# A change to a kernel

A Trainium2 kernel in Tile for eight cores. Each change is traced through the code before it is run; then its result is given, and at the end why.

## The inputs

From the reference program:

~~~python
D_MODEL = 1024
BATCH = 1
SEQ = 512
DEPTH = 2
N_MIXERS = 2
N_SUB = 3
D_FF = 2816
MLSTM_HEADS = 8
MLSTM_DQK = D_MODEL // (2 * MLSTM_HEADS)
MLSTM_DV = D_MODEL // MLSTM_HEADS
MLSTM_CHUNK = 64
CONV_WIDTH = 4
MLSTM_QK_COLS = 2 * MLSTM_HEADS * MLSTM_DQK
MLSTM_V_COLS = MLSTM_HEADS * MLSTM_DV
MLSTM_PROJ = MLSTM_QK_COLS + 2 * MLSTM_V_COLS + 2 * MLSTM_HEADS
DIL_GROUPS = ((128, 1), (512, 4), (2048, 16))
N_GROUPS = len(DIL_GROUPS)
ATTN_HEADS = 8
ATTN_HEAD_DIM = D_MODEL // ATTN_HEADS
ATTN_PROJ = N_GROUPS * 3 * ATTN_HEADS * ATTN_HEAD_DIM
ALPHA = (2 * DEPTH) ** 0.25
BETA = (8 * DEPTH) ** -0.25
LN_EPS = 1e-5
RMS_EPS = 1e-6
N_MLSTM_LAYERS = (DEPTH + 1) // 2
N_ATTN_LAYERS = DEPTH // 2
kernel_name = 'hybrid_mlstm_dilated_attn_macaron_deepnorm_adaln'
~~~

The reference program's inputs, by name, type and shape, before any split over the cores:

~~~text
x: bfloat16 [1, 512, 1024]
c: bfloat16 [1, 1024]
ada_w: bfloat16 [2, 1024, 9216]
ada_b: bfloat16 [2, 9216]
ln_g: bfloat16 [2, 3, 1024]
ln_b: bfloat16 [2, 3, 1024]
ffn_w_in: bfloat16 [2, 2, 1024, 5632]
ffn_w_out: bfloat16 [2, 2, 2816, 1024]
mlstm_w_in: bfloat16 [1, 1024, 3088]
mlstm_gate_bias: bfloat16 [1, 16]
mlstm_conv_w: bfloat16 [1, 4, 1024]
mlstm_head_gain: bfloat16 [1, 1024]
mlstm_w_out: bfloat16 [1, 1024, 1024]
attn_w_in: bfloat16 [1, 1024, 9216]
attn_w_out: bfloat16 [1, 1024, 1024]
~~~

## The kernel

This version passes the check below. Parts that the changes do not touch are left out, as marked.

~~~python
import ml_dtypes
import numpy as np
from concourse import bass, mybir
F32 = mybir.dt.float32
BF = mybir.dt.bfloat16
I32 = mybir.dt.int32
OP = mybir.AluOpType
AF = mybir.ActivationFunctionType
AX = mybir.AxisListType
ALPHA = 4.0 ** 0.25
LN_EPS = 1e-5
# ... lines 12 to 17 stand in the diff
        "c": (None, CORES),
        "ada_w": (None, CORES, None),
# ... lines 20 to 24 left out
def _consts():
# ... lines 26 to 28 left out
    utri = (p <= f).astype(np.float32)
    m0 = np.concatenate([np.where(f >= p, 0, NEG), np.where(f <= p, 0, NEG)], 1)
    ms = []
    for d in (4, 16):
        full = np.where((f - p) % d == 0, 0, NEG)
        caus = np.where(((f - p) % d == 0) & (f <= p), 0, NEG)
# ... lines 35 to 41 stand in the diff
        self.free = dict(P=0.0, V=0.0, S=0.0, G=0.0)
        self.limits = {k: [0.0] * v for k, v in limits.items()}
# ... lines 44 to 46 left out
        self.now = 0.0
        self.tset = None
    def spawn(self, gen, ready, prio):
        self.n += 1
# ... lines 51 to 56 stand in the diff
        self.limits[tag].append(self.now)
    def _step(self, task, first=False):
        try:
            task[4] = next(task[0]) if first else task[0].send(self.now)
        except StopIteration:
            return
        self.tasks.append(task)
    def switch(self, req):
# ... lines 65 to 87 stand in the diff
            if req[0] == "wait":
                t[1] = max(t[1], req[1]["t"])
                self.now = t[1]
            elif req[0] == "acq":
                slot = min(self.limits[req[1]])
                self.limits[req[1]].remove(slot)
                t[1] = max(t[1], slot)
                self.now = t[1]
            else:
                st = max(t[1], self.free[req[0][0]])
                en = st + req[1] + self.switch(req)
                if req[0][1:]:
                    self.tset = req[0]
                self.free[req[0][0]] = en
# ... lines 102 to 109 stand in the diff
    out = outs[0]
    GRP = [list(range(8))]
# ... lines 112 to 117 left out
    with tc.sbuf_pool(name="wp", bufs=1) as wp, tc.sbuf_pool(name="sb", bufs=1) as sb, tc.psum_pool(name="ps", bufs=1) as ps:
# ... lines 119 to 128 left out
            return ps.tile([128, 2, 128], F32, name="pA", tag="pA", bufs=3)
        def psB():
            return ps.tile([128, 4, 128], F32, name="pB", tag="pB", bufs=2)
# ... lines 132 to 155 left out
        wi, wo = {}, {}
        def load_ffn(i):
            l, s = divmod(i, 2)
            wi[i] = wp.tile([128, 8, 2, 352], BF, name=f"wi{i}", tag="wi", bufs=2)
            wo[i] = wp.tile([128, 3, 1024], BF, name=f"wo{i}", tag="wo", bufs=2)
# ... lines 161 to 164 left out
            for m in range(3):
                M = 128 if m < 2 else 96
                dma(out=wo[i][0:M, m, :], in_=w2[128 * m:128 * m + M, :])
        wm = wp.tile([128, 8, 386], BF, name="wm")
        wmo = wp.tile([128, 1024], BF, name="wmo")
        brow = wp.tile([1, 2], BF, name="brow")
# ... lines 171 to 176 stand in the diff
        def load_mlstm():
            src = ins["mlstm_w_in"][0].rearrange("(k p) f -> p k f", p=128)
# ... lines 179 to 203 left out
        onesf = wp.tile([128, 128], F32, name="onesf")
# ... lines 205 to 230 left out
        rsb = [[wp.tile([128, 8, 8, 16], BF, name=f"rs{i}_{c}") for c in range(4)] for i in range(2)]
        agb = [[wp.tile([128, 8, 8, 16], BF, name=f"ag{i}_{c}") for c in range(4)] for i in range(2)]
        orecv = [agb[0][c][:].rearrange("p R g r -> p R (g r)") for c in range(4)]
        xr = [[wp.tile([128, 8, 16], F32, name=f"xr{i}_{c}") for c in range(4)] for i in range(2)]
        shared = [t[:] for t in arecv + rsb[0] + rsb[1] + agb[0] + agb[1]]
        def bc(ap):
            return ap.unsqueeze(2).to_broadcast([128, 8, 16])
        def bs(ap):
# ... lines 239 to 245 stand in the diff
        ev_in = {(k, c): EM.event() for k in range(6) for c in range(4)}
        for k in (1, 4):
            ev_in[(k, -1)] = EM.event()
            ev_in[(k, -1)]["t"] = 0.0
        ev_conv, ev_k, ev_v, ev_v4 = ([EM.event() for _ in range(4)] for _ in range(4))
# ... lines 251 to 260 stand in the diff
            nxt = iter(list(cc.sems))
            load_ffn(0)
# ... lines 263 to 275 left out
            def bcast(dst, src, acq, **kw):
                sem = next(nxt)
                inc = cc.remote_dma_broadcast_einops(dst, src, remote_sem=sem, **kw)
                cc.wait_inc(sem, inc, acquire=[acq])
# ... lines 280 to 308 left out
            def t_param():
# ... lines 310 to 317 left out
                EM.fire(ev_par)
                yield ("V", 0.2)
                V.tensor_copy(pcol[:], pp[:, 0:96])
                EM.release("pX")
                yield ("V", 0.2)
                V.tensor_scalar(palpha[:], pcol[:, 0:96], ALPHA, None, op0=OP.mult)
            def t_conv():
                yield ("acq", "pX")
                yield ("P", 0.3)
                pp = psC()
                T.matmul(pp[:, 0:5], lhsT=grow[:], rhs=ident[0:5, 0:5], start=True, stop=True)
                yield ("V", 0.2)
# ... lines 330 to 335 stand in the diff
                yield ("V", 0.4)
                V.tensor_scalar(wmo[:], wmo[:], ccol[:, 4:5], 0.5, op0=OP.mult, op1=OP.mult)
            def t_ada(k):
                yield ("acq", "pX")
                yield ("P", 0.7)
                pa = psS()
                for j in range(24):
                    T.matmul(pa[:, j:j + 1], lhsT=adat[k][:, j, :], rhs=cond[:], start=True, stop=True)
                yield ("V", 0.1)
                asb = sb.tile([128, 24], F32, name="asb", tag="asb", bufs=2)
                V.tensor_copy(asb[:], pa[:, 0:24])
# ... lines 347 to 353 stand in the diff
                m = wp.tile([128, 24], F32, name=f"mod{k}")
                V.tensor_reduce(m[:], arecv[k][:].rearrange("p r f -> p f r"), axis=AX.X, op=OP.add)
                yield ("V", 0.1)
                V.tensor_tensor(m[:], m[:], acol[:, 24 * k:24 * k + 24], op=OP.add)
                yield ("V", 0.1)
                A = wp.tile([128, 8], F32, name=f"A{k}")
                V.tensor_scalar(A[:], m[:, 8:16], 1.0, None, op0=OP.add)
                gt = wp.tile([128, 8], F32, name=f"gt{k}")
                w = 1.0 if k % 3 == 1 else 0.5
                yield ("V", 0.1)
                V.tensor_scalar(gt[:], m[:, 16:24], 1.0, w, op0=OP.add, op1=OP.mult)
                B = m[:, 0:8]
                if k:
                    yield ("V", 0.1)
                    Bt = wp.tile([128, 8], F32, name=f"B{k}")
                    V.tensor_tensor(Bt[:], lnb(k - 1), A[:], op=OP.mult)
                    yield ("V", 0.1)
                    V.tensor_tensor(A[:], lng(k - 1), A[:], op=OP.mult)
                    yield ("V", 0.1)
                    V.tensor_tensor(Bt[:], Bt[:], m[:, 0:8], op=OP.add)
                    B = Bt[:]
                mods[k] = (A[:], B, gt[:])
                EM.fire(ev_m[k])
            def send_h(k, c, h):
# ... lines 378 to 384 stand in the diff
                h1 = sb.tile([128, 8, 16], F32, name="h1", tag="h1", bufs=3)
                yield ("V", 0.21)
                V.tensor_tensor(h1[:], xT[:, :, c, :], bc(A), op=OP.mult)
                h = sb.tile([128, 8, 16], BF, name="h", tag="h", bufs=3)
                yield ("V", 0.21)
                V.tensor_tensor(h[:], h1[:], bc(B), op=OP.add)
                yield ("G", 0.15)
# ... lines 392 to 424 stand in the diff
                yield ("acq", "ffn")
                hT = agb[k % 2][c]
                acts = [None] * 3
                evs = []
                def act(m, M, pa, ev):
                    yield ("Ss", 0.22)
                    sg = sb.tile([128, 128], F32, name="sg", tag="sg", bufs=4)
                    S.activation(sg[0:M, :], pa[0:M, 0, :], AF.Silu)
                    yield ("V", 0.22)
                    a = sb.tile([128, 128], BF, name="act", tag="act", bufs=6)
                    V.tensor_tensor(a[0:M, :], sg[0:M, :], pa[0:M, 1, :], op=OP.mult)
# ... lines 436 to 441 stand in the diff
                    yield ("P", 1.05, 0)
                    pa = psA()
# ... lines 444 to 463 stand in the diff
                for kk in range(8):
                    T.matmul(pv[:, 256:258], lhsT=hc[:, kk, :], rhs=wm[:, kk, 384:386], start=kk == 0, stop=False)
                T.matmul(pv[:, 256:258], lhsT=onesb[0:1, :], rhs=brow[:], start=False, stop=True)
                ev_g, ev_q, ev_so, ev_i, ev_dn = EM.event(), EM.event(), EM.event(), EM.event(), EM.event()
                R = {}
                def vo():
                    yield ("P", 1.05)
                    for kk in range(8):
                        T.matmul(pv[:, 0:256], lhsT=hc[:, kk, :], rhs=wm[:, kk, 128:384], start=kk == 0, stop=kk == 7)
                    yield ("S", 0.2)
                    S.activation(mvR[:, c, 0:128], pv[:, 0:128], AF.Copy)
                    yield ("S", 0.2)
                    so = sb.tile([128, 128], F32, name="so", tag="so", bufs=3)
                    S.activation(so[:], pv[:, 128:256], AF.Tanh, scale=0.5)
                    R["so"] = so
                    EM.release("pX")
                    if c:
                        yield ("wait", ev_v[c - 1])
                    EM.fire(ev_v[c])
                    EM.fire(ev_so)
                def qk():
                    yield ("acq", "pA")
                    yield ("P", 0.55)
                    pa = psA()
                    for kk in range(8):
                        T.matmul(pa[:, 0, :], lhsT=wm[:, kk, 0:128], rhs=hT[:, :, kk, :], start=kk == 0, stop=kk == 7)
                    yield ("S", 0.2)
                    S.activation(qkp[:, 3 + 128 * c:131 + 128 * c], pa[:, 0, :], AF.Copy)
                    if c:
                        yield ("wait", ev_conv[c - 1])
                    EM.fire(ev_conv[c])
                    yield ("P", 0.27)
                    for j in range(4):
                        T.matmul(pa[:, 1, :], lhsT=cdiag[:, j, :], rhs=qkp[:, 128 * c + j:128 * c + j + 128], start=j == 0, stop=j == 3)
                    yield ("S", 0.2)
                    th = sb.tile([128, 128], F32, name="cth", tag="cth", bufs=2)
                    S.activation(th[:], pa[:, 1, :], AF.Tanh, scale=0.5)
                    yield ("V", 0.25)
                    q = sb.tile([64, 128], BF, name="mq", tag="mq", bufs=4)
                    V.scalar_tensor_tensor(q[:], th[0:64, :], 1.0, pa[0:64, 1, :], op0=OP.add, op1=OP.mult)
                    yield ("V", 0.25)
                    V.scalar_tensor_tensor(mkT[:, 128 * c:128 * c + 128], th[64:128, :], 1.0, pa[64:128, 1, :], op0=OP.add, op1=OP.mult)
                    R["q"] = q
                    EM.release("pA")
                    if c:
                        yield ("wait", ev_k[c - 1])
# ... lines 510 to 517 stand in the diff
                    yield ("G", 0.26)
                    li = sb.tile([128, 128], F32, name="li", tag="li", bufs=2)
                    G.tensor_scalar(li[:], onesf[:], gt[:, 0:1], 0.0, op0=OP.mult, op1=OP.add)
                    R["li"] = li
                    EM.fire(ev_i)
                sm = sb.tile([128, 12], F32, name="gsm", tag="gsm", bufs=4)
                f, e, lf = gt[:, 1:2], sm[:, 1:2], sm[:, 5:6]
                e2, pa_, pb_, pd_, mf = (sm[:, i:i + 1] for i in (2, 3, 4, 7, 8))
                c0, c1, c2, c3, c4, c5, c6 = LOG1P
                yield ("V", 0.07)
# ... lines 528 to 534 stand in the diff
                V.tensor_scalar(pd_, e, -c5, -c4, op0=OP.mult, op1=OP.add)
                yield ("V", 0.07, 0)
                V.tensor_scalar(pb_, e, -c3, -c2, op0=OP.mult, op1=OP.add)
                yield ("V", 0.07, 0)
                V.scalar_tensor_tensor(pd_, e2, -c6, pd_, op0=OP.mult, op1=OP.add)
                yield ("V", 0.07, 0)
                V.tensor_scalar(pa_, e, -c1, -c0, op0=OP.mult, op1=OP.add)
# ... lines 542 to 544 left out
                V.tensor_scalar(pd_, pd_, e2, pb_, op0=OP.mult, op1=OP.add)
                yield ("V", 0.07)
# ... lines 547 to 561 stand in the diff
                Mr = sb.tile([128, 128], F32, name="Mr", tag="Mr", bufs=3)
                Cn = wp.tile([128, 2], F32, name=f"carry{c}")
# ... lines 564 to 566 left out
                else:
                    Cp = mst["C"]
                    yield ("V", 0.07)
                    V.tensor_tensor(col[:, 0:1], mst["M"], Cp, op=OP.add)
                    Mp = col[:, 0:1]
                yield ("V", 0.07, 0)
                V.tensor_tensor(sm[:, 6:7], gt[:, 0:1], pf[:, 128:129], op=OP.subtract)
                yield ("V", 0.38)
                V.tensor_tensor_scan(Mr[:], pf[:, 0:128], zrow[:], Mp, op0=OP.max, op1=OP.add)
# ... lines 576 to 583 left out
                if c:
                    yield ("V", 0.07, 0)
                    bias = sb.tile([128, 4], F32, name="mbias", tag="mbias", bufs=4)
                    V.tensor_scalar(bias[:, 0:c], gcol[:, 0:c], Cp, None, op0=OP.add)
                yield ("V", 0.08, 0)
                V.tensor_tensor(gcol[:, c:c + 1], sm[:, 6:7], Cp, op=OP.subtract)
                EM.fire(ev_in[(k, c)])
                def guard():
                    yield ("V", 0.08, 0)
                    V.tensor_scalar(col[:, 4:5], pf[:, 128:129], -2.0, None, op0=OP.mult)
                    EM.release("pX")
                    yield ("V", 0.27)
                    dj = sb.tile([128, 128], F32, name="dj", tag="dj", bufs=2)
                    V.tensor_tensor_reduce(out=dj[:], in0=Mr[:], in1=identf[:], scale=1.0, scalar=0.0, op0=OP.mult, op1=OP.add, accum_out=col[:, 1:2])
# ... lines 598 to 604 stand in the diff
                for tk in [c] + list(range(c)):
                    if tk == c:
                        D = D0
                        yield ("Se", 0.2, 0)
                        S.activation(D[:], D[:], AF.Exp, scale=-1.0)
                    else:
                        D = sb.tile([128, 128], F32, name="D", tag="D", bufs=5)
                        yield ("Se", 0.29, 0)
                        S.activation(D[:], Mr[:], AF.Exp, scale=-1.0, bias=bias[:, tk:tk + 1])
                    Ds[tk] = D
                yield ("acq", "pB")
                yield ("P", 0.07 * (c + 1))
                pS = psB()
                for tk in range(c + 1):
                    T.matmul(pS[:, tk, :], lhsT=mkT[:, 128 * tk:128 * tk + 128], rhs=q[:], start=True, stop=True)
# ... lines 620 to 626 stand in the diff
                yield ("wait", ev_so)
                yield ("acq", "pA")
                yield ("P", 0.07 * (c + 1))
                pn = psA()
                pnf = pn[:].rearrange("p a b -> p (a b)")
                for tk in range(c + 1):
                    T.matmul(pnf[:, 0:129], lhsT=sDs[tk][:], rhs=mvR[:, tk, :], start=tk == 0, stop=tk == c)
                den = sb.tile([128, 6], F32, name="den", tag="den", bufs=4)
                t1 = sb.tile([128, 128], F32, name="t1", tag="t1", bufs=3)
                def dent1():
                    yield ("V", 0.08, 0)
                    V.tensor_copy(den[:, 0:1], pnf[:, 128:129])
# ... lines 639 to 645 stand in the diff
                yield ("wait", ev_dn)
                EM.release("pA")
                yield ("wait", ev_g)
# ... lines 649 to 651 left out
                V.tensor_scalar(den[:, 3:4], den[:, 2:3], RMS_EPS, col[:, 3:4], op0=OP.mult, op1=OP.add)
                yield ("G", 0.5)
                G.tensor_tensor(den[:, 4:5], den[:, 3:4], mhalf[:], op=OP.pow)
# ... lines 655 to 657 left out
                yield ("acq", "pA")
                yield ("P", 0.1)
                pt = ps.tile([128, 4, 128], BF, name="pT", tag="pA", bufs=3)
                T.transpose(pt[:, 0, :], yr[:], ident[:])
                yield ("S", 0.2)
                yy = sb.tile([128, 128], BF, name="yy", tag="yy", bufs=3)
# ... lines 664 to 678 stand in the diff
                    yield ("S", 0.2)
                    S.activation(qs[:, g, :], pa[:, 0, :], AF.Copy)
                    yield ("S", 0.2)
                    S.activation(kT[:, g, 128 * c:128 * c + 128], pa[:, 1, :], AF.Copy)
                    EM.release("pA")
                    EM.fire(e)
                for g in range(3):
                    yield ("acq", "pA")
                    yield ("P", 1.05, 0)
                    pa = psA()
                    for t in range(2):
# ... lines 690 to 696 stand in the diff
                for kk in range(8):
                    T.matmul(pv[:, 0:3, :], lhsT=hc[:, kk, :], rhs=wa[:, kk, 2::3, :], start=kk == 0, stop=kk == 7)
                vev = EM.event()
                def vcopy():
                    yield ("S", 0.45)
# ... lines 702 to 708 stand in the diff
                nt = sum(ns)
                yield ("acq", "att")
# ... lines 711 to 713 left out
                mev = []
                def score(g, e):
                    yield ("wait", qev[g])
                    if c:
                        yield ("wait", ev_ak[(c - 1, g)])
                    EM.fire(ev_ak[(c, g)])
                    yield ("acq", "pX")
                    n = 128 * ns[g]
                    yield ("P", 0.066 * ns[g])
                    pS = psC()
                    T.matmul(pS[:, 0:n], lhsT=qs[:, g, :], rhs=kT[:, g, 128 * (c + 1) - n:128 * (c + 1)], start=True, stop=True)
                    yield ("V", 0.1 + 0.135 * ns[g])
                    V.tensor_tensor_reduce(out=sc[:, offs[g]:offs[g] + ns[g], :].rearrange("p a b -> p (a b)"), in0=pS[:, 0:n], in1=maskf[:, mo[g]:mo[g] + n],
                                           scale=128.0 ** -0.5, scalar=-3.0e38, op0=OP.add, op1=OP.max, accum_out=mx[:, g:g + 1])
                    EM.release("pX")
# ... lines 729 to 735 stand in the diff
                V.tensor_reduce(mx[:, 3:4], mx[:, 0:3], axis=AX.X, op=OP.max, negate=True)
                yield ("Se", 0.2 + 0.095 * nt)
                P = sb.tile([128, 10, 128], BF, name="aP", tag="aP", bufs=2)
                S.activation(P[:, 0:nt, :].rearrange("p a b -> p (a b)"), sc[:, 0:nt, :].rearrange("p a b -> p (a b)"), AF.Exp, bias=mx[:, 3:4], accum_out=mx[:, 4:5])
# ... lines 740 to 745 left out
                tev = []
                def pt_copy(b0, b1, pt, e, n):
                    if n % 2 == 0:
                        yield ("V", 0.1 + 0.135 * (b1 - b0))
                        V.tensor_copy(PT[:, b0:b1, :], pt[:, 0:128 * (b1 - b0)].rearrange("p (a b) -> p a b", b=128))
                    else:
                        yield ("S", 0.2 + 0.095 * (b1 - b0))
                        S.activation(PT[:, b0:b1, :], pt[:, 0:128 * (b1 - b0)].rearrange("p (a b) -> p a b", b=128), AF.Copy)
                    EM.release("pX")
                    EM.fire(e)
                for n, b0 in enumerate(range(0, nt, 4)):
                    b1 = min(nt, b0 + 4)
                    yield ("acq", "pX")
                    yield ("P", 0.07 * (b1 - b0), 0)
                    pt = psC()
# ... lines 761 to 767 stand in the diff
                EM.fire(ev_v4[c])
                for e in tev:
                    yield ("wait", e)
                yield ("acq", "pA")
                yield ("P", 0.07 * nt)
                po = psA()
                b = 0
                for g in range(3):
                    for j in range(ns[g]):
                        T.matmul(po[:, 0, :], lhsT=vR[:, c + 1 - ns[g] + j, g, :], rhs=PT[:, b, :], start=b == 0, stop=b == nt - 1)
                        b += 1
                yield ("S", 0.2)
                oT = sb.tile([128, 128], BF, name="aoT", tag="aoT", bufs=2)
                S.activation(oT[:], po[:, 0, :], AF.Copy)
# ... lines 782 to 795 stand in the diff
                    st = psS()
                    for R in range(8):
                        T.matmul(st[:, 0:128], lhsT=ident[:], rhs=recv[:, R, :, :], start=R == 0, stop=R == 7)
                    yield ("V", 0.24)
                    V.tensor_tensor(z[:], st[:, 0:128].rearrange("p (g r) -> p g r", g=8), bc(gt), op=OP.mult)
                else:
                    s1 = sb.tile([128, 4, 128], BF, name="s1", tag="s1", bufs=1)
                    s2 = sb.tile([128, 2, 128], BF, name="s2", tag="s2", bufs=2)
                    rv = recv[:].rearrange("p R g r -> p R (g r)")
                    yield ("V", 0.34)
                    V.tensor_tensor(s1[:], rv[:, 0:4, :], rv[:, 4:8, :], op=OP.add)
                    yield ("V", 0.2)
                    V.tensor_tensor(s2[:], s1[:, 0:2, :], s1[:, 2:4, :], op=OP.add)
                    yield ("V", 0.2)
                    V.tensor_tensor(z[:].rearrange("p g r -> p (g r)"), s2[:, 0, :], s2[:, 1, :], op=OP.add)
                    yield ("V", 0.2)
                    V.tensor_tensor(z[:], z[:], bc(gt), op=OP.mult)
# ... lines 813 to 822 stand in the diff
                if not by_pe:
                    st = psS()
                for g in range(8):
                    T.matmul(st[:, 128:160], lhsT=onesl[:], rhs=zz[:, :, g, :], start=g == 0, stop=g == 7)
                w = sb.tile([128, 6, 16], F32, name="stw", tag="stw", bufs=3)
                mu, e2, v, y, t, m2 = st[:, 128:144], st[:, 144:160], w[:, 1, :], w[:, 2, :], w[:, 3, :], w[:, 0, :]
                zc = sb.tile([128, 8, 16], F32, name="zc", tag="zc", bufs=3)
                yield ("S", 0.08)
                S.activation(m2, mu, AF.Square)
                yield ("V", 0.09, 0)
                V.scalar_tensor_tensor(v, e2, LN_EPS, m2, op0=OP.add, op1=OP.subtract)
                yield ("V", 0.24, 0)
                V.tensor_tensor(zc[:], z[:], bs(mu), op=OP.subtract)
                EM.release("pX")
                yield ("V", 0.08, 0)
                V.tensor_scalar(y.bitcast(I32), v.bitcast(I32), -0.5, float(0x5F3759DF), op0=OP.mult, op1=OP.add)
                last = k == 5
                zA = sb.tile([128, 8, 16], F32, name="zA", tag="zA", bufs=3)
                if not last:
# ... lines 842 to 856 stand in the diff
                    V.tensor_tensor(h1[:], zA[:], bs(y), op=OP.mult)
                    h = sb.tile([128, 8, 16], BF, name="h", tag="h", bufs=3)
                    yield ("V", 0.2)
                    V.tensor_tensor(h[:], h1[:], bc(B), op=OP.add)
                    yield ("G", 0.15)
                    send_h(k + 1, c, h)
                    zn = sb.tile([128, 8, 16], F32, name="zn", tag="zn", bufs=3)
                    yield ("G", 0.36)
                    G.tensor_tensor(zn[:], zc[:], bs(y), op=OP.mult)
                    yield ("G", 0.36)
                    G.tensor_tensor(zn[:], zn[:], bc(palpha[:, 8 * k:8 * k + 8]), op=OP.mult)
                    yield ("G", 0.36)
                    G.tensor_tensor(xr[(k + 1) % 2][c][:], zn[:], bc(palpha[:, 48 + 8 * k:56 + 8 * k]), op=OP.add)
                    EM.release("post")
                else:
# ... lines 872 to 878 left out
                    pt = psC()
# ... lines 880 to 882 left out
                    S.activation(fs[:], pt[:, 0:128], AF.Copy)
                    EM.release("pX")
                    EM.release("post")
                    yield ("G", 0.15)
                    bcast(orecv[c], fs[:], agb[0][c][:], repeat="R p f -> S p R f")
                    dst = out[0, 128 * c:128 * c + 128, :].rearrange("(R r) (g p) -> (r g) R p", R=8, g=8)
                    nc.sync.dma_start(out=dst[:, 0:4, :], in_=orecv[c][:, 0:4, :])
                    nc.sync.dma_start(out=dst[:, 4:8, :], in_=orecv[c][:, 4:8, :])
            EM.spawn(t_start(), 3.0, -8)
            EM.spawn(t_warm(), 6.6, -3)
            EM.spawn(t_param(), 6.5, -3)
# ... lines 894 to 900 stand in the diff
            print("EVH", " ".join("%d%d:%.0f" % (k, c, (ev_h[(k,c)]["t"] or 0)) for k in range(6) for c in range(4)))
~~~

## The check

Each version is built for the chip and then run in the instruction-level simulator with its race detector on. The run must end, and the outputs must be finite and agree with the reference within bounds. A version can fail by a data race, a semaphore race, a deadlock, NaN or inf, wrong values, a read of memory that it has not written, or a refusal by the build. The simulator fills memory that was never written with NaN and refuses most reads of bytes that still belong to an earlier tile. Tile gives a tile its slot at its first write; tiles of one tag take their slots in the order in which the code first writes them, while other ready work may be reordered; a deadlock over slots is found when the kernel is built.

## Change 1, to the kernel above

~~~diff
--- before.py
+++ after.py
@@ -12,6 +12,7 @@
 RMS_EPS = 1e-6
 NEG = -1.0e30
 LOG1P = (0.99999893, -0.49988376, 0.33125863, -0.23573773, 0.1505704, -0.06759748, 0.01453925)
+RSQ = (1.87641343, -1.2517366, 0.37532364)
 CORES = ("core_a", "core_b", "hbm")
 def input_shard_spec():
     return {
@@ -35,7 +36,7 @@
         ms.append(np.concatenate([full, full, full, caus], 1))
     cmask = np.where(p <= f, 0, 1.0e30).astype(np.float32)
     return ident, utri, cmask, np.concatenate([m0] + ms, 1).astype(ml_dtypes.bfloat16)
-SWITCH = 0
+WINDOW = 0.05
 class Emit:
     HOP = 0.15
     def __init__(self, limits):
@@ -51,6 +52,8 @@
         self._step([gen, ready, prio, self.n, None], first=True)
     def event(self):
         return {"t": None}
+    def done(self):
+        return {"t": self.now}
     def fire(self, ev, dt=0.0):
         ev["t"] = self.now + dt
     def release(self, tag):
@@ -65,23 +68,22 @@
         return 1.28 if req[0][1:] and req[0] != self.tset else 0.0
     def run(self):
         while self.tasks:
-            best = None
+            cand = []
             for t in self.tasks:
                 req = t[4]
                 if req[0] == "wait":
-                    if req[1]["t"] is None:
-                        continue
-                    key = (max(t[1], req[1]["t"]) - 1e9, t[2], t[3])
+                    if req[1]["t"] is not None:
+                        cand.append((-1e9, t[2], t[3], t))
                 elif req[0] == "acq":
-                    if not self.limits[req[1]]:
-                        continue
-                    key = (max(t[1], min(self.limits[req[1]])) - 0.3, t[2], t[3])
+                    if self.limits[req[1]]:
+                        cand.append((max(t[1], min(self.limits[req[1]])) - 0.3, t[2], t[3], t))
                 else:
-                    key = (max(t[1], self.free[req[0][0]]) + WPR * t[2] + SWITCH * self.switch(req), t[2], t[3])
-                if best is None or key < best[0]:
-                    best = (key, t)
-            if best is None:
+                    cand.append((max(t[1], self.free[req[0][0]]), t[2], t[3], t))
+            if not cand:
                 raise RuntimeError("emission deadlock: %r" % [(t[4], t[2]) for t in self.tasks])
+            lim = min(x[0] for x in cand) + WINDOW
+            best = min((x[1], x[0], x[2], x[3]) for x in cand if x[0] <= lim)
+            best = (best, best[3])
             t = best[1]
             self.tasks.remove(t)
             req = t[4]
@@ -102,8 +104,12 @@
                 self.now = en + self.HOP
                 t[1] = en + (0.0 if len(req) > 2 else self.HOP)
             self._step(t)
-JIT = [[-1, 0, 1, 1], [0, -1, 1, 0], [0, -1, 1, 1], [1, 0, 0, 1], [0, -1, -1, 0], [-1, 0, 0, 0]]
-WPR = 0.002
+JIT = [[0, 0, 0, 0]] * 6
+BY_PE = [[0, 0, 0, 0], [1, 1, 1, 1], [0, 0, 0, 0], [0, 0, 0, 0], [1, 1, 1, 1], [0, 0, 0, 1]]
+HC = [1] * 8
+ZA = [1] * 24
+PK, PC = 4, 0.5
+OFF = dict(f=16, m=-8, a=-8, p=-4)
 def kernel(tc, ins, outs):
     nc = tc.nc
     V, S, G, T = nc.vector, nc.scalar, nc.gpsimd, nc.tensor
@@ -171,6 +177,7 @@
         wa = wp.tile([128, 8, 9, 128], BF, name="wa")
         wao = wp.tile([128, 1024], BF, name="wao")
         utri = wp.tile([128, 128], F32, name="utri")
+        nutri = wp.tile([128, 128], F32, name="nutri")
         cmask = wp.tile([128, 128], F32, name="cmask")
         identf = wp.tile([128, 128], F32, name="identf")
         maskf = wp.tile([128, 1280], BF, name="maskf")
@@ -239,7 +246,7 @@
             return ap.unsqueeze(1).to_broadcast([128, 8, 16])
         mods = {}
         mst = {}
-        EM = Emit(dict(pA=3, pB=2, pX=3, snd=3, post=3, ffn=2, cell=3, att=2))
+        EM = Emit(dict(pA=3, pB=2, pX=3, op=1, snd=3, post=3, ffn=2, cell=3, att=2))
         ev_h = {(k, c): EM.event() for k in range(6) for c in range(4)}
         ev_m = [EM.event() for _ in range(6)]
         ev_par = EM.event()
@@ -251,10 +258,9 @@
         ev_ak = {(c, g): EM.event() for c in range(4) for g in range(3)}
         def exch():
             return 2.4 if 18 < EM.now < 90 else 1.9
-        PO = 4
         AO = 20
-        def PR(k, c):
-            return 4 * k + c + JIT[k][c]
+        def PR(k, c, ty):
+            return PK * k + PC * c + OFF[ty] + JIT[k][c]
         ENG = mybir.EngineType
         with tc.collective(replica_groups=GRP, shared_outs=shared, sems=58) as cc, \
                 tc.manual_schedule(engines={ENG.PE, ENG.Activation, ENG.DVE, ENG.Pool, ENG.SP}):
@@ -330,6 +336,8 @@
                 ccol = wp.tile([128, 5], F32, name="ccol")
                 V.tensor_copy(ccol[:], pp[:, 0:5])
                 EM.release("pX")
+                yield ("G", 0.3)
+                G.tensor_scalar(nutri[:], utri[:], -1.0, 0.0, op0=OP.mult, op1=OP.add)
                 for j in range(4):
                     yield ("V", 0.15)
                     V.tensor_scalar(cdiag[:, j, :], ident[:], ccol[:, j:j + 1], None, op0=OP.mult)
@@ -347,7 +355,7 @@
                 EM.release("pX")
                 yield ("G", 0.15)
                 bcast(arecv[k][:], asb[:], arecv[k][:], repeat="R p f -> S p R f")
-                EM.spawn(t_mod(k), EM.now + exch(), PR(k, 0) - AO)
+                EM.spawn(t_mod(k), EM.now + exch(), PR(k, 0, "p") - AO)
             def t_mod(k):
                 yield ("wait", ev_par)
                 yield ("V", 0.3)
@@ -378,7 +386,7 @@
                 dst = agb[k % 2][c]
                 bcast(dst[:].rearrange("p R g r -> p R (g r)"), h[:].rearrange("p g r -> p (g r)"), dst[:], repeat="R p f -> S p R f")
                 EM.fire(ev_h[(k, c)], exch())
-                EM.spawn({1: t_mlstm, 4: t_attn}.get(k, t_ffn)(*((k, c) if k not in (1, 4) else (c,))), EM.now, PR(k, c))
+                EM.spawn({1: t_mlstm, 4: t_attn}.get(k, t_ffn)(*((k, c) if k not in (1, 4) else (c,))), EM.now, PR(k, c, {1: "m", 4: "a"}.get(k, "f")))
             def t_h0(c):
                 yield ("wait", ev_m[0])
                 A, B, _ = mods[0]
@@ -392,33 +400,40 @@
                 send_h(0, c, h)
                 yield ("G", 0.3)
                 G.tensor_scalar(xr[0][c][:], xT[:, :, c, :], ALPHA, 0.0, op0=OP.mult, op1=OP.add)
-            def t_out(k, c, wts, acts):
+            def t_out(k, c, wts, acts, evs):
+                yield ("wait", evs[0])
+                yield ("acq", "op")
                 yield ("acq", "snd")
+                yield ("acq", "pB")
+                yield ("acq", "pB")
+                pbs = [psB(), psB()]
                 snd = sb.tile([128, 8, 8, 16], BF, name="snd", tag="snd", bufs=3)
                 done = []
                 def evac(hf, pb, ev):
-                    yield ("S", 0.55)
+                    yield ("S", 0.5)
                     S.activation(snd[:, :, 4 * hf:4 * hf + 4, :].rearrange("p d g r -> p g d r"),
                                  pb[:].rearrange("p g (d r) -> p g d r", d=8), AF.Copy)
                     EM.release("pB")
                     EM.fire(ev)
-                for hf in range(2):
-                    yield ("acq", "pB")
-                    yield ("P", 0.267 * len(acts), 0)
-                    pb = psB()
-                    for s4 in range(4):
-                        g = 4 * hf + s4
-                        for m, (w, a) in enumerate(zip(wts, acts)):
-                            T.matmul(pb[:, s4, :], lhsT=w[:, 128 * g:128 * g + 128], rhs=a, start=m == 0, stop=m == len(acts) - 1)
-                    done.append(EM.event())
-                    EM.spawn(evac(hf, pb, done[-1]), EM.now, PR(k, c))
+                n = len(wts)
+                for m in range(n):
+                    yield ("wait", evs[m])
+                    for hf in range(2):
+                        yield ("P", 0.267, 0)
+                        for s4 in range(4):
+                            g = 4 * hf + s4
+                            T.matmul(pbs[hf][:, s4, :], lhsT=wts[m][:, 128 * g:128 * g + 128], rhs=acts[m], start=m == 0 and s4 == 0, stop=m == n - 1 and s4 == 3)
+                        if m == n - 1:
+                            done.append(EM.event())
+                            EM.spawn(evac(hf, pbs[hf], done[-1]), EM.now, PR(k, c, "p"))
+                EM.release("op")
                 for ev in done:
                     yield ("wait", ev)
                 yield ("G", 0.15)
                 dst = rsb[k % 2][c]
                 bcast(dst[:].rearrange("p R g r -> p R (g r)"), snd[:].rearrange("p d g r -> p d (g r)"), dst[:], rearrange="R p S f -> S p R f")
                 EM.release("snd")
-                EM.spawn(t_post(k, c), EM.now + exch(), PR(k, c) - PO)
+                EM.spawn(t_post(k, c), EM.now + exch(), PR(k, c, "p"))
             def t_ffn(k, c):
                 i = (k // 3) * 2 + (1 if k % 3 == 2 else 0)
                 yield ("wait", ev_h[(k, c)])
@@ -436,6 +451,8 @@
                     acts[m] = a[0:M, :]
                     EM.release("pA")
                     EM.fire(ev)
+                evs += [EM.event() for _ in range(3)]
+                EM.spawn(t_out(k, c, [wo[i][0:128, 0, :], wo[i][0:128, 1, :], wo[i][0:96, 2, :]], acts, evs), EM.now, PR(k, c, "f"))
                 for m in range(3):
                     M = 128 if m < 2 else 96
                     yield ("acq", "pA")
@@ -444,20 +461,22 @@
                     for t in range(2):
                         for kk in range(8):
                             T.matmul(pa[0:M, t, :], lhsT=wi[i][:, kk, t, 128 * m:128 * m + M], rhs=hT[:, :, kk, :], start=kk == 0, stop=kk == 7)
-                    evs.append(EM.event())
-                    EM.spawn(act(m, M, pa, evs[-1]), EM.now, PR(k, c))
-                for ev in evs:
-                    yield ("wait", ev)
+                    EM.spawn(act(m, M, pa, evs[m]), EM.now, PR(k, c, "f"))
                 EM.release("ffn")
-                yield from t_out(k, c, [wo[i][0:128, 0, :], wo[i][0:128, 1, :], wo[i][0:96, 2, :]], acts)
             def t_mlstm(c):
                 k = 1
                 yield ("wait", ev_h[(k, c)])
                 yield ("acq", "cell")
                 hT = agb[1][c]
                 hc = sb.tile([128, 8, 128], BF, name="hc", tag="hc", bufs=3)
-                yield ("V", 0.35)
-                V.tensor_copy(hc[:].rearrange("p g (R r) -> p g R r", R=8), hT[:].rearrange("p R g r -> p g R r"))
+                if HC[c]:
+                    for q in range(2):
+                        yield ("S", 0.53, q - 1) if q == 0 else ("S", 0.53)
+                        S.activation(hc[:, 4 * q:4 * q + 4, :].rearrange("p g (R r) -> p g R r", R=8),
+                                     hT[:, :, 4 * q:4 * q + 4, :].rearrange("p R g r -> p g R r"), AF.Copy)
+                else:
+                    yield ("V", 0.35)
+                    V.tensor_copy(hc[:].rearrange("p g (R r) -> p g R r", R=8), hT[:].rearrange("p R g r -> p g R r"))
                 yield ("acq", "pX")
                 yield ("P", 0.25)
                 pv = psC()
@@ -510,8 +529,8 @@
                     EM.fire(ev_k[c])
                     EM.fire(ev_q)
                 gt = sb.tile([128, 2], F32, name="gates", tag="gates", bufs=4)
-                EM.spawn(qk(), EM.now, PR(k, c))
-                EM.spawn(vo(), EM.now, PR(k, c))
+                EM.spawn(qk(), EM.now, PR(k, c, "m"))
+                EM.spawn(vo(), EM.now, PR(k, c, "m"))
                 yield ("V", 0.07)
                 V.tensor_copy(gt[:], pv[:, 256:258])
                 def irow():
@@ -528,7 +547,7 @@
                 V.scalar_tensor_tensor(sm[:, 0:1], f, -1.0, f, op0=OP.mult, op1=OP.min)
                 yield ("Se", 0.1)
                 S.activation(e, sm[:, 0:1], AF.Exp)
-                EM.spawn(irow(), EM.now - 0.4, PR(k, c))
+                EM.spawn(irow(), EM.now - 0.4, PR(k, c, "m"))
                 yield ("V", 0.07, 0)
                 V.tensor_tensor(e2, e, e, op=OP.mult)
                 yield ("V", 0.07, 0)
@@ -547,15 +566,15 @@
                 V.tensor_scalar(pd_, pd_, e2, pa_, op0=OP.mult, op1=OP.add)
                 yield ("V", 0.07)
                 V.tensor_scalar(lf, pd_, e, mf, op0=OP.mult, op1=OP.add)
-                yield ("V", 0.2)
+                yield ("S", 0.29)
                 lfr = sb.tile([128, 128], F32, name="lfr", tag="lfr", bufs=2)
-                V.tensor_scalar(lfr[:], onesf[:], lf, -1.0, op0=OP.mult, op1=OP.mult)
+                S.activation(lfr[:], onesf[:], AF.Copy, scale=lf)
                 yield ("wait", ev_i)
                 yield ("acq", "pX")
                 yield ("P", 0.9)
                 pf = psC()
                 T.matmul(pf[:, 0:128], lhsT=R["li"][:], rhs=identf[:], start=True, stop=False)
-                T.matmul(pf[:, 0:128], lhsT=lfr[:], rhs=utri[:], start=False, stop=True)
+                T.matmul(pf[:, 0:128], lhsT=lfr[:], rhs=nutri[:], start=False, stop=True)
                 T.matmul(pf[:, 128:129], lhsT=utri[:], rhs=lf, start=True, stop=True)
                 T.matmul(pf[:, 129:130], lhsT=onesf[:], rhs=lf, start=True, stop=True)
                 yield ("wait", ev_in[(k, c - 1)])
@@ -598,7 +617,7 @@
                     yield ("Se", 0.1)
                     S.activation(col[:, 2:3], col[:, 1:2], AF.Exp, scale=-2.0, bias=col[:, 4:5])
                     EM.fire(ev_g)
-                EM.spawn(guard(), EM.now, PR(k, c))
+                EM.spawn(guard(), EM.now, PR(k, c, "m"))
                 Ds = {}
                 yield ("wait", ev_q)
                 q = R["q"]
@@ -620,7 +639,7 @@
                 sDs = []
                 for tk in range(c + 1):
                     yield ("V", 0.21, 0)
-                    sD = sb.tile([128, 128], BF, name="sD", tag="sD", bufs=6)
+                    sD = sb.tile([128, 128], BF, name="sD", tag="sD", bufs=5)
                     V.scalar_tensor_tensor(sD[:], pS[:, tk, :], 0.125 * 0.25, Ds[tk][:], op0=OP.mult, op1=OP.mult)
                     sDs.append(sD)
                 EM.release("pB")
@@ -639,7 +658,7 @@
                     yield ("V", 0.25)
                     V.scalar_tensor_tensor(t1[:], R["so"][:], 1.0, pnf[:, 0:128], op0=OP.add, op1=OP.mult)
                     EM.fire(ev_dn)
-                EM.spawn(dent1(), EM.now, PR(k, c))
+                EM.spawn(dent1(), EM.now, PR(k, c, "m"))
                 yield ("S", 0.25)
                 junk = sb.tile([128, 128], F32, name="junk", tag="junk", bufs=2)
                 S.activation(junk[:], pnf[:, 0:128], AF.Square, scale=128.0 ** -0.5, accum_out=col[:, 3:4])
@@ -664,15 +683,21 @@
                 S.activation(yy[:], pt[:, 0, :], AF.Copy)
                 EM.release("pA")
                 EM.release("cell")
-                yield from t_out(1, c, [wmo[:]], [yy[:]])
+                EM.spawn(t_out(1, c, [wmo[:]], [yy[:]], [EM.done()]), EM.now, PR(k, c, "m"))
             def t_attn(c):
                 k = 4
                 yield ("wait", ev_h[(k, c)])
                 yield ("acq", "cell")
                 hT = agb[0][c]
                 hc = sb.tile([128, 8, 128], BF, name="hc", tag="hc", bufs=3)
-                yield ("V", 0.4, 0)
-                V.tensor_copy(hc[:].rearrange("p g (R r) -> p g R r", R=8), hT[:].rearrange("p R g r -> p g R r"))
+                if HC[4 + c]:
+                    for q in range(2):
+                        yield ("S", 0.53, q - 1) if q == 0 else ("S", 0.53)
+                        S.activation(hc[:, 4 * q:4 * q + 4, :].rearrange("p g (R r) -> p g R r", R=8),
+                                     hT[:, :, 4 * q:4 * q + 4, :].rearrange("p R g r -> p g R r"), AF.Copy)
+                else:
+                    yield ("V", 0.35)
+                    V.tensor_copy(hc[:].rearrange("p g (R r) -> p g R r", R=8), hT[:].rearrange("p R g r -> p g R r"))
                 qs = sb.tile([128, 3, 128], BF, name="aq", tag="aq", bufs=3)
                 qev = []
                 def ev(g, pa, e):
@@ -690,7 +715,7 @@
                         for kk in range(8):
                             T.matmul(pa[:, t, :], lhsT=wa[:, kk, 3 * g + t, :], rhs=hT[:, :, kk, :], start=kk == 0, stop=kk == 7)
                     qev.append(EM.event())
-                    EM.spawn(ev(g, pa, qev[-1]), EM.now, PR(k, c))
+                    EM.spawn(ev(g, pa, qev[-1]), EM.now, PR(k, c, "a"))
                 yield ("acq", "pB")
                 yield ("P", 1.6, 0)
                 pv = psB()
@@ -702,7 +727,7 @@
                     S.activation(vR[:, c, :, :], pv[:, 0:3, :], AF.Copy)
                     EM.release("pB")
                     EM.fire(vev)
-                EM.spawn(vcopy(), EM.now, PR(k, c))
+                EM.spawn(vcopy(), EM.now, PR(k, c, "a"))
                 n0 = min(c, 1) + 1
                 ns = [n0, c + 1, c + 1]
                 offs = [0, n0, n0 + c + 1]
@@ -729,7 +754,7 @@
                     EM.fire(e)
                 for g in range(3):
                     mev.append(EM.event())
-                    EM.spawn(score(g, mev[-1]), EM.now, PR(k, c))
+                    EM.spawn(score(g, mev[-1]), EM.now, PR(k, c, "a"))
                 for e in mev:
                     yield ("wait", e)
                 yield ("V", 0.08)
@@ -761,7 +786,7 @@
                     for b in range(b0, b1):
                         T.matmul(pt[:, 128 * (b - b0):128 * (b - b0) + 128], lhsT=P[:, b, :], rhs=dg[:], start=True, stop=True)
                     tev.append(EM.event())
-                    EM.spawn(pt_copy(b0, b1, pt, tev[-1], n), EM.now, PR(k, c))
+                    EM.spawn(pt_copy(b0, b1, pt, tev[-1], n), EM.now, PR(k, c, "a"))
                 yield ("wait", vev)
                 if c:
                     yield ("wait", ev_v4[c - 1])
@@ -782,14 +807,14 @@
                 EM.release("pA")
                 EM.release("cell")
                 EM.release("att")
-                yield from t_out(4, c, [wao[:]], [oT[:]])
+                EM.spawn(t_out(4, c, [wao[:]], [oT[:]], [EM.done()]), EM.now, PR(k, c, "a"))
             def t_post(k, c):
                 recv = rsb[k % 2][c]
                 yield ("wait", ev_m[k])
                 gt = mods[k][2]
                 yield ("acq", "post")
                 z = sb.tile([128, 8, 16], F32, name="z", tag="z", bufs=3)
-                by_pe = k in (1, 4) or (k == 5 and c == 3)
+                by_pe = BY_PE[k][c]
                 if by_pe:
                     yield ("acq", "pX")
                     yield ("P", 0.54)
@@ -813,10 +838,15 @@
                 yield ("V", 0.2)
                 V.tensor_tensor(z[:], z[:], xr[k % 2][c][:], op=OP.add)
                 zz = sb.tile([128, 2, 8, 16], BF, name="zz", tag="zz", bufs=3)
-                yield ("S", 0.2, 0)
-                S.activation(zz[:, 0], z[:], AF.Copy)
-                yield ("S", 0.2)
-                S.activation(zz[:, 1], z[:], AF.Square)
+                ev_sq = EM.event()
+                def square():
+                    yield ("S", 0.2)
+                    S.activation(zz[:, 1], z[:], AF.Square)
+                    EM.fire(ev_sq)
+                EM.spawn(square(), EM.now, PR(k, c, "p"))
+                yield ("V", 0.14)
+                V.tensor_copy(zz[:, 0], z[:])
+                yield ("wait", ev_sq)
                 if not by_pe:
                     yield ("acq", "pX")
                 yield ("P", 0.3)
@@ -842,15 +872,26 @@
                     yield ("wait", ev_m[k + 1])
                 A = lng(5) if last else mods[k + 1][0]
                 B = lnb(5) if last else mods[k + 1][1]
-                yield ("V", 0.2, 0)
-                V.tensor_tensor(zA[:], zc[:], bc(A), op=OP.mult)
-                for _ in range(2):
-                    yield ("V", 0.08)
-                    V.tensor_tensor(t, y, y, op=OP.mult)
-                    yield ("V", 0.08)
-                    V.scalar_tensor_tensor(t, t, -0.5, v, op0=OP.mult, op1=OP.mult)
-                    yield ("V", 0.08)
-                    V.scalar_tensor_tensor(y, t, 1.5, y, op0=OP.add, op1=OP.mult)
+                ev_za = EM.event()
+                def scaled(eng, tag, dt):
+                    yield (tag, dt)
+                    eng.tensor_tensor(zA[:], zc[:], bc(A), op=OP.mult)
+                    EM.fire(ev_za)
+                if ZA[4 * k + c]:
+                    EM.spawn(scaled(G, "G", 0.41), EM.now, PR(k, c, "p"))
+                else:
+                    EM.spawn(scaled(V, "V", 0.2), EM.now - EM.HOP, PR(k, c, "p"))
+                yield ("V", 0.08)
+                V.tensor_tensor(t, y, y, op=OP.mult)
+                yield ("V", 0.08)
+                V.tensor_tensor(t, t, v, op=OP.mult)
+                yield ("V", 0.08)
+                V.tensor_scalar(m2, t, RSQ[2], RSQ[1], op0=OP.mult, op1=OP.add)
+                yield ("V", 0.08)
+                V.tensor_tensor(t, m2, t, op=OP.mult)
+                yield ("V", 0.08)
+                V.scalar_tensor_tensor(y, t, RSQ[0], y, op0=OP.add, op1=OP.mult)
+                yield ("wait", ev_za)
                 if not last:
                     h1 = sb.tile([128, 8, 16], F32, name="h1", tag="h1", bufs=3)
                     yield ("V", 0.2)
@@ -894,7 +935,7 @@
             EM.spawn(t_x(), 6.0, -4)
             EM.spawn(t_conv(), 24.0, 3)
             for k, r in ((1, 18.5), (2, 36.0), (3, 56.0), (4, 80.0), (5, 100.0)):
-                EM.spawn(t_ada(k), r, PR(k, 0) - AO)
+                EM.spawn(t_ada(k), r, PR(k, 0, "p") - AO)
             EM.run()
             mst["est"] = max(EM.free.values())
             print("EMIT estimate", EM.free)
~~~

### Trace

1. Hunks in order.
- `RSQ`: three coefficients. `SWITCH`/`WPR`/`PO` go; `WINDOW`, `PK`, `PC`, `OFF`, `BY_PE`, `HC`, `ZA` come.
- `Emit`: `done()`, and `run` picks by priority inside a 0.05 window.
- `nutri`: [128,128] F32, 512 B per partition.
- New token `op=1`; `PR(k, c, ty)`.
- `t_conv`: GpSimd write of `nutri`.
- `t_out`: both `pB` tiles at once, m outermost, new start/stop flags, waits per m.
- `t_ffn`: spawns `t_out` early and frees `ffn` without waiting for the acts.
- `t_mlstm`/`t_attn`: `hc` copied by ScalarE in two halves; `t_out` spawned.
- `lfr` on ScalarE, `nutri` in the `pf` matmul; tag `sD` 6 to 5.
- `t_post`: `BY_PE`, square as its own task, `zz[:, 0]` on VectorE, `zA` on GpSimd, a new rsqrt step.

2. Flags in `t_out`: `start=m == 0 and s4 == 0, stop=m == n - 1 and s4 == 3`. Does s4=1 add onto old data? A `pB` tile is 4*128*4 = 2048 B, exactly one bank. For m=0, s4=0 the start clears the written bits of the whole bank on the quadrants written; the output has 128 partitions, so all four. s4=1,2,3 at m=0 then find clear bits and overwrite. m=1 and m=2 find set bits and add. The Trainium skill's PSUM page names this form: the start only on the first matmul of the bank, later groups in disjoint columns. With n=1 (mLSTM, attention) s4=0 starts and the others overwrite. The stop flag has no effect on the hardware by the same page. A start on every s4==0 would have wiped sums, but m==0 bounds it.

3. Can another matmul enter that bank between m=0 and m=2? Two `acq "pB"` take both tokens; each is returned only in `evac`, after its read of that tile is emitted. mLSTM scores and attention v need a `pB` token too, so none starts inside. hf=0's evac reads bank 0 while PE writes bank 1; different banks.

4. Operands: wts[2] has 96 rows, `acts[2]` is `a[0:96]`. `acts` is the shared list; `act` stores `acts[m]` before `EM.fire(ev)`, and `t_out` waits `evs[m]` before use. `evs +=` binds t_ffn's local list before the spawn. `EM.done()` gives a time that is not None, so the first wait passes.

5. Does token holding close a ring? `t_out` holds op, snd and two pB while waiting for `evs[1..2]`, which need pA. The pA holders are act (ScalarE, VectorE), `qk`, `ev`, and the numerator, and none asks for pB while holding pA. A scores task holds one pB and gives it back after its VectorE ops. `op` keeps two `t_out` from each taking one pB. `snd` returns after a send that needs no op. No ring.

6. Tile slots without tokens. `act` has 6 slots and `ffn` now returns earlier: chunks 0 and 1 fill six, chunk 2's first act needs `out` m=0 of chunk 0 read. Chunk 0's `t_out` has a lower priority number (16 against 17) and is ready during chunk 0's own projections, about 3 us ahead. An inversion needs pB kept away that long; possible only in an odd schedule.
`sD` with 5: c=3 writes 4 before its matmul, so one chunk fits. c=2's three and c=3's four make seven, so c=3's third waits for c=2's first numerator matmul. The carry chain (`ev_in`) and priority put c=2 ahead, but nothing printed enforces it. This leaves a small deadlock chance.

7. `run`: tuples are (prio, key, n, t); n is unique per task, so lists are never compared. A wait's key -1e9 drains waits first. No printed line still uses `SWITCH`, `WPR` or `PO`, and every printed `PR` call has three arguments.

8. `nutri`: is it written before it is read? The only write is in `t_conv`, ready at 24.0, priority 3; no event ties it to `pf`. `t_conv` needs pX, P 0.3, V 0.2, then G 0.3, so about 25.5. mLSTM chunk 0 needs `ev_m[1]` from `t_ada(1)` at 18.5 plus an exchange of 2.4 (about 23), then h sent and another 2.4, then hc, gates and the log chain before `pf`: near 29 or later. `post` tasks at -4 outrank 3 on V and G, but their chains have gaps. `cdiag` and the in-place `wmo` scaling have the same dependence on time. `cdiag` is tighter, since `qk` needs it near 27 to 28: V copy plus four scalings at about 0.3 each end near 27 on an idle engine. Chunk 0's FFN, three projections at 1.05, its output, its exchange and its post must all come before h(1,0), which pushes `qk` further out. This closes by estimated time, not by a line. `utri`'s load is in left-out lines.

9. Sign: before, lfr = -lf with utri; now lfr = lf with nutri = -utri. The products agree. `scale=lf` is a [128,1] F32 per-partition operand, which ACTIVATE takes. GpSimd reads and writes SBUF only here.

10. `hc` halves: out `hc[:, 4q:4q+4, :]` as [128,4,8,16], in `hT[:, :, 4q:4q+4, :]` permuted to [128,4,8,16]. q=0 covers g 0..3, q=1 covers 4..7. The name q is later rebound by `q = R["q"]`; `qk` has its own. The remote rewrite of `agb[1][c]` for k=3 needs this core's output for k=1, which depends on both the `hc` and `qk` reads. ScalarE's new read is inside that chain.

11. `t_post` stats: `zz[:, 1]` on ScalarE, `zz[:, 0]` on VectorE; the matmul follows both, through `wait ev_sq` and program order. `BY_PE` reproduces the old set: k 1, 4 and (5,3). `mu` and `e2` stay in PSUM; each VectorE op has one PSUM input.

12. `zA` on GpSimd reads `zc` and `bc(A)`, all SBUF; `zc` is written before. `wait ev_za` stands before the branch, so both the h1 path and the last path see it. `post=3` matches its 3 slots.

13. Rsqrt: t = y*y*v; m2 = 0.3753t - 1.2517; t = m2*t; y = (t + 1.8764)*y. At t=1 the factor is 1.0000005. The seed is off by up to 3.4 percent, t about 0.93 to 1.07, and the cubic remainder 5/16*e^3 is about 1e-4, below bf16's rounding. `m2` is reused after `v` has read it, in VectorE order that Tile guards.

14. Space: +512 B for `nutri`, -256 B for one `sD`. Growth is 256 B; the total cannot be formed from the printed lines.

15. Weighing: no certain fault found. What remains is the SBUF total that step 14 leaves open and, on unlucky emission orders, a slot ring through `act` or `sD`, or `t_conv` too late. The riskiest new access is the s4=1 matmul without a start, closed by `start=m == 0 and s4 == 0` over a tile that fills one bank. The forecast is a pass.

Verdict before the run: it passes the check (chance of passing: 77 in 100).

### Result

The version passed the check.

## Why change 1 passed

A near version was refused by the build:

~~~text
ValueError: Not enough space for pool "sb" with 69.375 kb per partition, max_allocated=0 in MemoryType.SB. There was 69.25 kb per partition left
Pool allocated at kernel.py:153
~~~

From that version to this one:

~~~diff
--- before.py
+++ after.py
@@ -423,5 +423,5 @@
                         for s4 in range(4):
                             g = 4 * hf + s4
-                            T.matmul(pbs[hf][:, s4, :], lhsT=wts[m][:, 128 * g:128 * g + 128], rhs=acts[m], start=m == 0, stop=m == n - 1)
+                            T.matmul(pbs[hf][:, s4, :], lhsT=wts[m][:, 128 * g:128 * g + 128], rhs=acts[m], start=m == 0 and s4 == 0, stop=m == n - 1 and s4 == 3)
                         if m == n - 1:
                             done.append(EM.event())
@@ -640,5 +640,5 @@
                 for tk in range(c + 1):
                     yield ("V", 0.21, 0)
-                    sD = sb.tile([128, 128], BF, name="sD", tag="sD", bufs=6)
+                    sD = sb.tile([128, 128], BF, name="sD", tag="sD", bufs=5)
                     V.scalar_tensor_tensor(sD[:], pS[:, tk, :], 0.125 * 0.25, Ds[tk][:], op0=OP.mult, op1=OP.mult)
                     sDs.append(sD)
~~~

The easiest places to break were the SBUF budget and the accumulation flags.

Space: `nutri` is [128, 128] F32, 512 B per partition, taken from `wp`. The near version, which already has it, was refused: pool "sb" needs 69.375 kb and 69.25 kb are left, 128 B short. One `sD` tile is [128, 128] BF, 256 B, so `bufs=5` brings the need to 69.125 kb, 128 B under. The rule comes from the message. Without `nutri` there would be 69.75 kb left, so the earlier kernel could hold six.

Flags: the other differing line had `start=m == 0` with m outermost. By the skill's PSUM page a start clears the written bits of the whole 2 KiB bank. s4 = 0 to 3 share one bank (4*128*4 = 2048 B), so the start of s4=3 would clear the bits of s4 = 0, 1 and 2, and their m=1 matmuls would overwrite the m=0 sums. On a chip the FFN outputs would be wrong; not run, since the build stopped first. In the earlier kernel m was innermost, so each group finished before the next start. Here `start=m == 0 and s4 == 0` clears once: s4 = 1 to 3 overwrite on clear bits, and later m add.

On a chip. No chip run of this version is shown, and a pass in the simulator leaves that open.

The trace in hindsight. The forecast was right. Step 2 decided the numerical side: 2048 B is one bank, one start per bank, later m add. No conclusion of a step is false, but the list of pA holders in step 5 is incomplete: the mLSTM transpose (`pt`, tag "pA") and the attention output (`po`) hold a pA token too. Each gives it back after one ScalarE copy and asks for no pB meanwhile, so the finding of no ring through pA and pB stands.

Step 14 counted the growth correctly (+512 B, -256 B) but left the total open; the message now supplies it, and this version fits by 128 B. The trace therefore did not see that `bufs=5` was what made the build possible.

Step 6 left slot rings over `act` and `sD` possible, and step 8 rested on estimated times for `t_conv`, with the load of `utri` in left-out lines. The pass settles these for the emission order that was built.

To carry over. When a loop swap leaves several accumulation groups open in one PSUM bank and quadrant, check that only the first matmul in that bank and quadrant has the start flag. When a constant tile is added to a nearly full SBUF, treat a lowered `bufs` as its payment: check both the bytes and the slot order.
